# A change to a kernel

A Trainium2 kernel in raw Bass. Each change is traced through the code before it is run; then its result is given, and at the end why.

## The inputs

From the reference program:

~~~python
D_MODEL = 1024
BATCH = 1
SEQ = 512
DEPTH = 2
DEC_BATCH = 1
DEC_SEQ = 64
PAST_LEN = 512
F32 = jnp.float32
CHUNK = 64
N_EVEN = (DEPTH + 1) // 2
N_ODD = DEPTH // 2
EPS = 1e-6
A_HEADS = 4
A_DK = D_MODEL // A_HEADS
A_DV = D_MODEL // A_HEADS
A_QK = A_HEADS * A_DK
A_W = A_HEADS * A_DV
B_HEADS = 4
B_DK = D_MODEL // B_HEADS
B_DV = D_MODEL // B_HEADS
B_QK = B_HEADS * B_DK
B_W = B_HEADS * B_DV
ROPE_BASE = 10000.0
C_HEADS = 4
C_DK = D_MODEL // 2 // C_HEADS
C_DV = D_MODEL // C_HEADS
C_QK = C_HEADS * C_DK
C_W = C_HEADS * C_DV
C_RANK = 16
C_TAU = 16.0
D_DK = 128
D_DV = 128
D_HEADS = D_MODEL // D_DK
D_QK = D_HEADS * D_DK
D_W = D_HEADS * D_DV
CONV_W = 4
CONV_CH = 2 * D_QK + D_W
EVEN_IN = 2 * A_QK + 2 * A_W + 2 * B_QK + B_W + A_W + B_W + 2 * A_HEADS
ODD_IN = 2 * C_QK + C_W + C_RANK + 2 * D_QK + D_W + 2 * D_HEADS + C_W + D_W
kernel_name = 'hybrid_stream_mlstm_ret_gla_gdn'
~~~

The reference program's inputs, by name, type and shape:

~~~text
x_prompt: float32 [1, 512, 1024]
x_sample: float32 [1, 64, 1024]
c_prompt: float32 [1, 1024]
c_sample: float32 [1, 1024]
state_mlstm_C: float32 [1, 1, 4, 256, 256]
state_mlstm_n: float32 [1, 1, 4, 256]
state_mlstm_m: float32 [1, 1, 4]
state_ret: float32 [1, 1, 4, 256, 256]
state_gla: float32 [1, 1, 4, 128, 256]
state_gdn: float32 [1, 1, 8, 128, 128]
cache_gdn_conv: float32 [1, 1, 3, 3072]
w_ada: float32 [2, 1024, 3072]
b_ada: float32 [2, 3072]
g_pre: float32 [2, 1024]
g_post: float32 [2, 1024]
w_in_even: float32 [1, 1024, 9224]
b_if_even: float32 [1, 8]
g_head_even: float32 [1, 2048]
w_out_even: float32 [1, 2048, 1024]
w_in_odd: float32 [1, 1024, 7200]
w_a2: float32 [1, 16, 512]
b_a2: float32 [1, 512]
conv_w: float32 [1, 4, 3072]
a_log: float32 [1, 8]
dt_bias: float32 [1, 8]
g_head_odd: float32 [1, 2048]
w_out_odd: float32 [1, 2048, 1024]
~~~

## The kernel

This version passes the check below. Parts that the changes do not touch are left out, as marked.

~~~python
from contextlib import ExitStack
import numpy as np
import concourse.bass as bass
from concourse import mybir
F32 = mybir.dt.float32
F32R = mybir.dt.float32r
U32 = mybir.dt.uint32
ACT = mybir.ActivationFunctionType
ALU = mybir.AluOpType
AX = mybir.AxisListType
P = 128
D = 1024
KT = D // P
SEQ, DEC = 512, 64
TOK = SEQ + DEC
HALF = TOK // 2
PT = SEQ // P
T = PT + 1
PAD = 2
EPS = 1e-6
NEG = -1e30
EVEN_H, GLA_H, GDN_H = 4, 4, 8
RANK = 16
LEVELS = (2, 8, 32)
COND = [0] * PT + [1]
def rows(t):
    return P if t < PT else DEC
def array_rows(t):
    return P if t < PT else DEC + PAD
def cols(t):
    return slice(t * P, t * P + rows(t))
# ... lines 32 to 53 left out
    where, at = {}, 0
# ... lines 55 to 60 left out
        self.sem, self.per, self.first = sem, per, first
    def done(self, turn, k):
        return self.sem, turn * self.per + (self.first + k + 1)
    def before(self, turn, k):
        return self.sem, turn * self.per + (self.first + k)
class Link:
    def __init__(self, eng, step, turn=0):
        self.eng, self.step, self.turn, self.k = eng, step, turn, 0
    def __call__(self, ins, n=1):
        ins.then_inc(self.step.sem, 1)
        self.eng.wait_ge(*self.step.done(self.turn, self.k))
        self.k += 1
    def close(self):
        assert self.k == self.step.per, (self.k, self.step.per)
class Phase:
    def __init__(self, nc, M, name, first=0):
        self.nc, self.M, self.name, self.first, self.ctx, self.counters, self.led = nc, M, name, first, ExitStack(), [], 0
# ... lines 78 to 90 left out
    def sb(self, name, shape, dt=F32):
        return self.ctx.enter_context(self.nc.sbuf_tensor(f"{self.name}_{name}", shape, dt))
# ... lines 93 to 106 left out
        last = pe.matmul(out, a, b, start=(n == 0), stop=(n == len(pairs) - 1))
    return last
def split_matmul(pe, out, w, x, first, last):
# ... lines 110 to 126 stand in the diff
QUARTER = D // 4
class FirstLoads:
    def __init__(self, ph, M, IN, phase):
        name, self.at = FIRST_TILES[phase]
# ... lines 131 to 147 left out
class Front:
    def __init__(self, nc, ph, M, IN, ada_at):
        self.M, self.IN = M, IN
        sb = ph.sb
        rest = M["negM"][:].rearrange("p h t -> p (h t)")
        self.vec = rest[:, 0:P]
# ... lines 154 to 182 left out
    def sp_first(self, sp):
        M, IN = self.M, self.IN
# ... lines 185 to 195 left out
    def sp_second(self, sp):
        M, IN = self.M, self.IN
# ... lines 198 to 200 left out
    def act(self, act, high_qk):
        M, IN, PS = self.M, self.IN, self.M["ps"]
        vec, conv = self.vec, self.conv_rows
        for src, at, n in ((IN["c_prompt"][0], 0, 8), (IN["c_sample"][0], 8, 8), (IN["g_pre"].rearrange("l n -> (l n)"), 16, 16),
                           (IN["g_head_even"][0], 32, 16), (IN["g_head_odd"][0], 48, 16), (IN["b_a2"][0], 64, 4),
                           (IN["b_ada"].rearrange("l n -> (l n)"), 68, 48)):
            act.dma_start(vec[at:at + n, :], src.rearrange("(r c) -> r c", c=P)).then_inc(self.rows_loaded.sem, 16)
        for src, at, n in ((IN["conv_w"][0].rearrange("j n -> (j n)"), 0, 96), (IN["g_post"].rearrange("l n -> (l n)"), 96, 16)):
# ... lines 209 to 228 left out
                act.activation(self.tc, M["vec"][:, 0:16], ACT.Tanh, scale=0.5).then_inc(self.tanh_done.sem, 1)
# ... lines 230 to 251 left out
        M = self.M
# ... lines 253 to 259 left out
            pool.tensor_tensor(self.rs[0:R, t:t + 1], self.ms[0:R, t:t + 1], M.c("half", R), ALU.pow).then_inc(self.rstd.sem, 1)
# ... lines 261 to 265 left out
        M, PS = self.M, self.M["ps"]
# ... lines 267 to 302 left out
        M, PS = self.M, self.M["ps"]
# ... lines 304 to 318 left out
        M, PS, vec = self.M, self.M["ps"], self.M["vec"]
# ... lines 320 to 375 left out
class MemoryGates:
    def __init__(self, ph, M, IN, OUT, front):
        sb, H = ph.sb, EVEN_H
        self.M, self.IN, self.OUT, self.front = M, IN, OUT, front
# ... lines 380 to 382 left out
        self.col, self.bro, self.arg = sb("gate_cols", [P, 3, T, H]), sb("gate_broadcast", [P, 2, T, H]), sb("gate_args", [P, 4, T, H])
        s = ph.fresh
        self.loaded, self.taken, self.cleared = s("gate_rows_loaded", 16 * 3), s("gate_rows_taken", 4), s("gate_cleared", 2)
        self.S = {n: s("gate_ls_" + n) for n in ("abs", "exp", "plus", "log")}
        self.step = s("gate_step", 3 + 2 * T)
        self.columns, self.neg_ready, self.neg_stored, self.neg_loaded = (
            s("gate_columns_copied", 3), s("neg_M_ready"), s("neg_M_stored", 16), s("neg_M_loaded", 16))
        self.rows_ready, self.cols_psum, self.args_ready, self.exps = s("gate_rows_ready"), s("gate_cols_psum"), s("gate_args_ready", 4), s("gate_exps")
        self.m_stored = s("m_stored", 32)
        self.ucol = s("ucol_ready")
    def sp_load(self, sp):
        IN, H = self.IN, EVEN_H
# ... lines 395 to 398 left out
        M, H = self.M, EVEN_H
# ... lines 400 to 411 left out
        for half in range(2):
# ... lines 413 to 425 left out
        act.activation(self.b, self.a, ACT.Exp, scale=-1.0).then_inc(self.S["exp"].sem, 1)
    def dve_plus(self, dve):
        dve.wait_ge(*self.S["exp"].done(0, 0))
        dve.tensor_scalar(self.b, self.b, 1.0, None, ALU.add).then_inc(self.S["plus"].sem, 1)
    def act_log(self, act):
        act.wait_ge(*self.S["plus"].done(0, 0))
        act.activation(self.a, self.b, ACT.Ln).then_inc(self.S["log"].sem, 1)
    def dve_cumulate(self, dve):
        M, H, step = self.M, EVEN_H, self.step
# ... lines 435 to 438 left out
            last = dve.tensor_tensor_scan(self.b[:, cols(t)], M.c("ones", H, rows(t)), self.f[:, cols(t)], 0.0, ALU.mult, ALU.add)
# ... lines 440 to 443 left out
        M, H, step, mprev = self.M, EVEN_H, self.step, self.mprev
# ... lines 445 to 463 left out
    def pe_columns(self, pe):
        M, H, PS = self.M, EVEN_H, self.M["ps"]
        pe.wait_ge(*self.rows_ready.done(0, 0))
        for n, r in enumerate((self.g, self.a, self.b)):
            for t in range(T):
                at = (n * T + t) * H
                pe.transpose(PS[5][0:rows(t), at:at + H], r[:, cols(t)], M.c("ident", H, H))
        for n, r in enumerate((self.mp_rows, self.me_rows)):
            at = (3 + n) * T * H
            last = pe.matmul(PS[5][:, at:at + T * H], M.c("ones", H), r[:].rearrange("p t h -> p (t h)"), start=True, stop=True)
        last.then_inc(self.cols_psum.sem, 1)
    def dve_columns(self, dve):
        M, H, bank, col, bro, arg = self.M, EVEN_H, self.M["ps"][5], self.col, self.bro, self.arg
        dve.wait_ge(*self.cols_psum.done(0, 0))
        dve.wait_ge(*self.cleared.done(0, 1))
        src = bank[:, 0:3 * T * H].rearrange("p (n t h) -> p n t h", n=3, t=T)
        dve.tensor_copy(col[:, :, 0:PT, :], src[:, :, 0:PT, :]).then_inc(self.columns.sem, 1)
        dve.tensor_copy(col[0:DEC, :, PT, :], src[0:DEC, :, PT, :]).then_inc(self.columns.sem, 1)
        dve.tensor_copy(bro[:].rearrange("p n t h -> p (n t h)"), bank[:, 3 * T * H:5 * T * H]).then_inc(self.columns.sem, 1)
        dve.wait_ge(*self.columns.done(0, 2))
        dve.tensor_copy(M["ucol"][:], col[:, 0]).then_inc(self.ucol.sem, 1)
        dve.tensor_tensor(arg[:, 0], bro[:, 0], col[:, 1], ALU.subtract).then_inc(self.args_ready.sem, 1)
        dve.tensor_tensor(arg[:, 1], col[:, 0], bro[:, 1], ALU.subtract).then_inc(self.args_ready.sem, 1)
        dve.tensor_tensor(arg[:, 2], bro[:, 0], bro[:, 1], ALU.subtract).then_inc(self.args_ready.sem, 1)
        dve.tensor_scalar(arg[:, 3], col[:, 2], -1.0, None, ALU.mult).then_inc(self.args_ready.sem, 1)
        dve.wait_ge(*self.ucol.done(0, 0))
        dve.wait_ge(*self.exps.done(0, 0))
        dve.wait_ge(*self.neg_loaded.done(0, 15))
    def act_columns(self, act):
        M = self.M
# ... lines 494 to 496 left out
    dve.scalar_tensor_tensor(a, x, -1.0, x, ALU.mult, ALU.max).then_inc(S["abs"].sem, 1)
class LaterModulation:
    def __init__(self, ph, M, IN, kind, acc, more, more_free):
        self.M, self.IN, self.kind, self.acc, self.more_free = M, IN, kind, acc, more_free
        tail = M["x"][:].rearrange("p t d -> p (t d)")[:, 4 * D:5 * D].rearrange("p (a c) -> p a c", a=2)
# ... lines 502 to 505 left out
        self.made, self.step = ph.fresh("modulation_made", 8), ph.fresh("modulation_step", 12)
# ... lines 507 to 522 left out
        M = self.M
# ... lines 524 to 535 left out
        M = self.M
# ... lines 537 to 544 left out
        M = self.M
# ... lines 546 to 552 left out
        dve.tensor_copy(out.rearrange("p a c m -> p (a c m)"), M["ps"][7][:, 256:264]).then_inc(self.total.sem, 1)
    def dve_finish(self, dve, h):
        M, vec, conv = self.M, self.M["vec"], self.M["conv"]
# ... lines 556 to 577 left out
class DeltaGates:
    def __init__(self, nc, ph, M, IN):
        sb, sig, H = ph.sb, ph.counter, GDN_H
        self.M, self.IN, self.H = M, IN, H
# ... lines 582 to 585 left out
        self.col, self.bro = sb("gate_cols", [P, 2, T, H]), sb("gate_broadcast", [P, T, H])
        self.arg = sb("gate_args", [P, 5, T, H])
# ... lines 588 to 591 left out
        self.step = OneShot(nc, ph, "gate_step")
# ... lines 593 to 601 left out
    def dve_abs(self, dve):
# ... lines 603 to 611 left out
    def dve_plus(self, dve):
# ... lines 613 to 617 left out
    def dve_decay(self, dve):
# ... lines 619 to 624 left out
    def dve_rows(self, dve):
        M, H, gi, rows_g = self.M, self.H, self.gi, self.grow
        dve.wait_ge(self.step.sem, 2)
        for t in range(T):
            last = dve.tensor_tensor_scan(rows_g[:, 0, cols(t)], M.c("ones", H, rows(t)), gi[:, 0, cols(t)], 0.0, ALU.mult, ALU.add)
        last.then_inc(self.step.sem, 1)
    def dve_ends(self, dve):
        M, H, gi, rows_g = self.M, self.H, self.gi, self.grow
        dve.wait_ge(self.step.sem, 3)
        dve.tensor_tensor(rows_g[:, 1, :], rows_g[:, 0, :], gi[:, 1, :], ALU.add)
        for t in range(T):
            end = t * P + rows(t) - 1
# ... lines 637 to 643 stand in the diff
                at = (n * T + t) * H
                pe.transpose(bank[0:rows(t), at:at + H], r[:, cols(t)], M.c("ident", H, H))
# ... lines 646 to 652 stand in the diff
        dve.tensor_copy(col[:, :, 0:PT, :], src[:, :, 0:PT, :])
        dve.tensor_copy(col[0:DEC, :, PT, :], src[0:DEC, :, PT, :])
        dve.tensor_copy(bro[:].rearrange("p t h -> p (t h)"), bank[:, 2 * T * H:3 * T * H]).then_inc(self.step.sem, 1)
        dve.wait_ge(self.step.sem, 4)
        dve.tensor_copy(M["Gcol"][:], col[:, 0])
        dve.tensor_copy(arg[:, 0], col[:, 0])
        dve.tensor_tensor(arg[:, 1], col[:, 0], col[:, 1], ALU.add)
        dve.tensor_copy(arg[:, 2], col[:, 1])
        dve.tensor_tensor(arg[:, 3], bro[:], col[:, 0], ALU.subtract)
        dve.tensor_copy(arg[:, 4], bro[:]).then_inc(self.args_ready.sem, 1)
        dve.wait_ge(self.exps.sem, 1)
        dve.tensor_scalar(M["gcols"][:, 2], M["gcols"][:, 2], 0.5, None, ALU.mult).then_inc(self.beta.sem, 1)
    def act_args(self, act):
        act.wait_ge(self.args_ready.sem, 1)
        act.activation(self.M["gcols"][:], self.arg[:], ACT.Exp).then_inc(self.exps.sem, 1)
class OneShot:
    def __init__(self, nc, ph, name):
        self.sem = nc.alloc_semaphore(f"{ph.name}_{name}")
        ph.counters.append(self)
def heads(nc, M, IN, OUT, kind):
    H, DV = 4, 256
    DT = {"A": 2, "B": 2, "C": 1}[kind]
# ... lines 675 to 682 stand in the diff
    S_in = IN[{"A": "state_mlstm_C", "B": "state_ret", "C": "state_gla"}[kind]][0, 0]
    pS = OUT[{"A": "pC", "B": "pret", "C": "pgla"}[kind]][0, 0]
    sS = OUT[{"A": "sC", "B": "sret", "C": "sgla"}[kind]][0, 0]
# ... lines 686 to 688 left out
    QS = (P if kind == "C" else DV) ** -0.5
    PS = M["ps"]
    with Phase(nc, M, {"A": "mlstm", "B": "retention", "C": "gla"}[kind], first=1) as ph:
        sb, sig = ph.sb, ph.counter
# ... lines 693 to 695 left out
        if kind == "C":
            chain = DeltaGates(nc, ph, M, IN)
        place = M["x"][:].rearrange("p t d -> p (t d)")
        rqk, rv = (place[:, i * 2 * D:(i + 1) * 2 * D].rearrange("p (a k c) -> p a k c", a=2, k=KT) for i in range(2))
        qkh, qkl = M["w_high"], M["w_low"]
        v_at = nc.sbuf_base
        vh, vl = (sb(n, [P, KT, NG + DV], F32R) for n in ("w_v_high", "w_v_low"))
        if kind == "A":
            front = Front(nc, ph, M, IN, v_at)
            chain = MemoryGates(ph, M, IN, OUT, front)
        later = None
        if kind in "AB":
# ... lines 708 to 712 left out
        qk = sb("qkT", [P, CT, TOK + PAD]) if kind == "B" else M["gT"][:].rearrange("p a t -> p (a t)")[
# ... lines 714 to 725 left out
        if kind == "A":
            E, arg = sb("E", [P, P]), sb("E_arg", [P, P])
            logit_ready, decay_ready = sig("logit_ready", T), sig("decay_ready", T)
        if kind in "BC":
            raw = sb("qkT_raw", [P, CT, TOK]) if kind == "B" else M["gT"][:, 12:12 + CT, :]
        if kind == "B":
            ra, rb = M["negM"][:, 0, :], M["negM"][:, 1, :]
        if kind == "C":
            wa = sb("w_a2", [RANK, P])
            la, lb, lc, bT = (sb(n, [P, TOK]) for n in ("ls_x", "ls_a", "ls_b", "cum_a"))
            ends = sb("block_ends", [P, 3, T])
            eend = sb("block_exps", [P, 3, T])
            Sc = sb("state_scaled", [P, DV])
# ... lines 739 to 749 stand in the diff
        sl = sig("state_loaded", 32 if kind == "A" else 16)
        p_st, s_st = led("prompt_state_stored", 32 if kind == "A" else 16), led("sample_state_stored", 32 if kind == "A" else 16)
        qk_psum, qk_copied, qk_ready = sig("qk_psum", NP, lead=NP), led("qk_copied", NP), sig("qk_ready")
# ... lines 753 to 755 left out
        (gates_used, v_psum, v_copied, kw_ready, intra_copied, state_psum, state_ready, g_ready, gT_psum, gT_copied) = (
            led(n, T) for n in ("gates_used", "v_psum", "v_copied", "kw_ready", "intra_copied", "state_psum", "state_ready",
                                "g_ready", "gT_psum", "gT_copied"))
        num_ready = led("num_ready", PT)
# ... lines 760 to 774 stand in the diff
            act.wait_ge(*wql[ct % 2].done(h, 16 * (ct // 2) + 15))
            qk_slot_free(act, h, ct)
            act.activation(qkh[:, ct % 2], rqk[:, ct % 2], ACT.Copy).then_inc(qk_high.sem, 1)
        def low_qk(dve, h, ct):
# ... lines 779 to 782 left out
            dve.tensor_tensor(qkl[:, ct % 2], rqk[:, ct % 2], qkh[:, ct % 2].bitcast(F32), ALU.subtract).then_inc(qk_low.sem, 1)
# ... lines 784 to 788 left out
        def low_v(dve, h, c):
            if c < 2:
                dve.wait_ge(*v_psum.before(h, 0))
            dve.wait_ge(*v_high.done(h, c))
            dve.tensor_tensor(vl[:, :, c * P:(c + 1) * P], rv[:, c % 2], vh[:, :, c * P:(c + 1) * P].bitcast(F32), ALU.subtract
                              ).then_inc(v_low.sem, 1)
        with nc.Block() as block:
            @block.sync
            def _(sp):
                def load_qk(h, ct):
                    c0 = q0 + ct * P if ct < DT else k0 + (ct - DT) * P
                    sp.dma_start(rqk[:, ct % 2], w_in[:, :, bass.ds(h * (DT * P) + c0, P)]).then_inc(wql[ct % 2].sem, 16)
                def load_v(h, c):
                    c0 = (gates0 + [v0])[c // 2] + c % 2 * P
                    sp.wait_ge(*(v_low.done(h, c - 2) if c >= 2 else v_low.before(h, 0)))
# ... lines 804 to 812 stand in the diff
                        sp.wait_ge(*qk_low.done(h, ct - 2))
                        load_qk(h, ct)
                    if later:
                        later.sp_load(sp, h, True)
                    for c in range(early, NC):
                        load_v(h, c)
                    if ahead is not None:
                        for ct in range(2):
                            sp.wait_ge(*qk_low.done(h, CT - 2 + ct))
                            load_qk(ahead, ct)
                    if kind == "A" and isinstance(h, int) and h == 0:
                        chain.sp_store(sp)
                    if kind != "A" and isinstance(h, int) and h == 0:
                        store_gates(M, sp, 0 if kind == "B" else 1)
                    if later:
                        later.sp_load(sp, h, False)
# ... lines 829 to 832 left out
                    front.sp_second(sp)
# ... lines 834 to 839 stand in the diff
                if kind == "C":
                    turn(1, 2)
                    chain.sp_store(sp)
# ... lines 843 to 845 left out
                sp.wait_ge(*qk_low.done(H - 1, CT - 1))
# ... lines 847 to 875 left out
                        pool.tensor_tensor(sm[0:R, 5:6], sm[0:R, 4:5], M.c("half", R), ALU.pow).then_inc(rstd_ready.sem, 1)
# ... lines 877 to 879 left out
            def _(pe):
                def turn_g(h, t):
                    pe.wait_ge(*g_ready.done(h, t))
                    pe.wait_ge(*gT_copied.before(h, t))
                    pe.sem_inc(M.passed, 1)
                    n = array_rows(t)
                    for d in range(2):
                        last = pe.transpose(PS[7][:, d * P:d * P + n], g[0:n, d * P:(d + 1) * P], M.c("ident", n, n))
# ... lines 888 to 917 stand in the diff
                            for k in range(KT):
                                pair = M["hT_pair"][:, k, :]
                                pe.matmul(PS[bank][:, 0:n], pair, vl[:, k, c0:c0 + n], start=(k == 0), stop=False)
# ... lines 921 to 930 left out
                    def project_v(t):
                        pe.wait_ge(*v_copied.before(h, t))
                        project(t, NG, DV, 3).then_inc(v_psum.sem, 1)
                    for t in range(T):
                        R, cs, n, vt = rows(t), cols(t), array_rows(t), v if t < PT else v_sample
                        at = slice(t * P, t * P + n)
                        if t == 0:
                            pe.wait_ge(*v_low.done(h, NG // P - 1))
# ... lines 939 to 945 stand in the diff
                        else:
                            project_v(t)
                        pe.wait_ge(*kw_ready.before(h, t))
                        matmul_chain(pe, PS[4][0:n, 0:R], [(qk[:, DT + d, at], qk[:, d, cs]) for d in range(DT)])
# ... lines 950 to 955 stand in the diff
                            pe.wait_ge(*num_ready.before(h, t - 1))
                            pe.wait_ge(*(sl.done(h, sl.per - 1) if t == PT else state_ready.before(h, t)))
# ... lines 958 to 968 left out
                        pe.wait_ge(*(nS_ready if kind == "C" else state_ready).before(h, t))
                        pe.sem_inc(M.passed, 1)
# ... lines 971 to 973 left out
                        if t:
# ... lines 975 to 1009 stand in the diff
                            if after[c] == n:
# ... lines 1011 to 1024 left out
                    for t in range(T):
# ... lines 1026 to 1029 left out
                        def tanh_gates():
# ... lines 1031 to 1035 left out
                                act.wait_ge(*gates_summed.done(h, 0))
                            act.activation(th[0:R, :], gs[:] if t == PT else PS[2][0:R, 0:NG], ACT.Tanh, scale=0.5
# ... lines 1038 to 1047 stand in the diff
                        act.wait_ge(*g_ready.before(h, t))
# ... lines 1049 to 1057 left out
                        if t in (1, 2):
                            high_qk(act, ahead, t - 1)
                            if ahead is None and kind in "AC":
                                qk_slot_free(act, H, t - 1)
# ... lines 1062 to 1067 stand in the diff
                            st = M.states_stored if kind == "A" and ahead is None else (p_st, s_st)[i].sem
                            act.dma_start((pS, sS)[i][bass.ds(h, 1)].rearrange("a (d p) v -> p (a d) v", p=P),
# ... lines 1070 to 1089 left out
            def _(dve):
                dve.memset(v_sample[:], 0.0).then_inc(cleared.sem, 1)
                if kind != "A":
                    dve.memset(qk[:, :, TOK:], 0.0).then_inc(cleared.sem, 1)
# ... lines 1094 to 1096 left out
                    dve.memset(v_sample[0:DEC, DV:NV], 1.0)
# ... lines 1098 to 1105 stand in the diff
                        done.append(h)
# ... lines 1107 to 1121 left out
                    elif kind == "B":
                        for i in range(2):
# ... lines 1124 to 1134 left out
                            dve.wait_ge(*qk_copied.done(h, 4 * i + 3))
                            x1, x2 = raw[:, 2 * i, :], raw[:, 2 * i + 1, :]
                            for a, b, out, op in ((x1, x2, 0, ALU.subtract), (x2, x1, 1, ALU.add)):
# ... lines 1138 to 1141 left out
                                    last.then_inc(qk_ready.sem, 1)
# ... lines 1143 to 1170 stand in the diff
                        dve.tensor_tensor(qk[:, 1, 0:TOK], raw[:, 1, :], lc[:], ALU.mult).then_inc(qk_ready.sem, 1)
                    for t in range(T):
                        R, cs = rows(t), cols(t)
                        S = St[t // PT]
# ... lines 1175 to 1207 left out
                        if t:
                            dve.wait_ge(*state_ready.before(h, t))
                        if kind == "C" and 0 < t < PT:
# ... lines 1211 to 1216 stand in the diff
                        dve.scalar_tensor_tensor(zs[0:R, :], th[0:R, NG - DV:NG], 1.0, gate_in, ALU.add, ALU.mult
# ... lines 1218 to 1223 stand in the diff
                            dve.wait_ge(*nS_ready.done(h, t))
                            if t == 0:
                                dve.tensor_copy(S[:, 0, :], nS[:]).then_inc(state_ready.sem, 1)
                            else:
                                dve.scalar_tensor_tensor(S[:, 0, :], S[:, 0, :], eend[:, 2, t:t + 1], nS[:], ALU.mult, ALU.add
                                                         ).then_inc(state_ready.sem, 1)
# ... lines 1230 to 1277 left out
                        if t in (1, 2):
                            low_qk(dve, ahead, t - 1)
                            if ahead is None and kind in "AC":
                                qk_slot_free(dve, H, t - 1)
# ... lines 1282 to 1292 stand in the diff
                elif kind == "B":
                    dve.sem_inc(qk_low.sem, 2)
# ... lines 1295 to 1297 left out
                if lead:
                    turn(0, 1, True)
                if kind == "C":
                    turn(1, 2)
                    chain.dve_columns(dve)
                with dve.Fori(2 if kind == "C" else lead, H - 1) as h:
                    turn(h, h + 1)
                turn(H - 1, None)
def gdn_heads(nc, M, IN, OUT):
    H = GDN_H
    NL = len(LEVELS)
    W = 3 + SEQ + 3 + DEC
    C = W - 3
    S0 = SEQ + 3
    PS = M["ps"]
# ... lines 1313 to 1319 left out
    with Phase(nc, M, "gdn", first=1) as ph:
        sb, sig = ph.sb, ph.counter
# ... lines 1322 to 1332 left out
        E = sb("E", [P, 2, TOK])
# ... lines 1334 to 1361 left out
        led.update(proj_psum=8, gT_copied=T)
# ... lines 1363 to 1373 left out
        def bank(n, t, width=DEC):
# ... lines 1375 to 1388 left out
        def project(pe, h, a, b):
            for i in range(a, b) if h is not None else ():
# ... lines 1391 to 1396 left out
                to = slice(half * HALF, (half + 1) * HALF)
# ... lines 1398 to 1447 left out
        def convolve(dve, h, ct, j0=0, j1=4):
# ... lines 1449 to 1481 left out
        def turn_g(pe, h, t):
            pe.wait_ge(*s["g_ready"].done(h, t))
            pe.wait_ge(*s["gT_copied"].before(h, t))
            pe.sem_inc(M.passed, 1)
            n = array_rows(t)
            pe.transpose(gT_bank(t, n), g[0:n, :], M.c("ident", n, n)).then_inc(s["gT_psum"].sem, 1)
# ... lines 1488 to 1802 left out
                    dve.tensor_copy(S[:], PS[4][:, 0:P]).then_inc(s["state_ready"].sem, 1)
# ... lines 1804 to 1806 left out
                                             ).then_inc(s["state_ready"].sem, 1)
# ... lines 1808 to 1846 left out
                pool.tensor_tensor(sm[0:R, t % 2, 2:3], sm[0:R, t % 2, 1:2], M.c("half", R), ALU.pow).then_inc(s["rstd_ready"].sem, 1)
# ... lines 1848 to 1934 left out
    H = GDN_H
    RANKS, ALPHA, BETA = 0, 32, 64
    PS = M["ps"]
# ... lines 1938 to 1944 left out
        sb, sig = ph.sb, ph.counter
# ... lines 1946 to 1949 left out
        raw = sb("w_raw", [P, 2, 4, QUARTER])
# ... lines 1951 to 1957 left out
        sq, half = sb("squares", [P, QUARTER]), sb("sample_half", [DEC, QUARTER])
# ... lines 1959 to 2051 left out
                    pool.tensor_tensor(rstd[0:R, t:t + 1], mean[0:R, t:t + 1], M.c("half", R), ALU.pow).then_inc(rstd_sig.sem, 1)
# ... lines 2053 to 2198 left out
                        act.activation(M["a1T"][0:RANK, to], PS[half_][RANKS:RANKS + RANK, 0:HALF], ACT.Copy).then_inc(gates_copied.sem, 1)
# ... lines 2200 to 2306 left out
    def c(self, name, n=P, m=None):
        a, b = self.at[name]
        return self["const"][0:n, a:(b if m is None else a + m)]
def build(nc, IN, OUT, at):
    with ExitStack() as ctx:
        def sb(name, shape):
            return ctx.enter_context(nc.sbuf_tensor(name, shape, F32))
        M = Memory()
        M.at = at
        M.left = []
        M.passed = ctx.enter_context(nc.semaphore("passed"))
        M.const_loaded = ctx.enter_context(nc.semaphore("const_loaded"))
        M.gates_stored = ctx.enter_context(nc.semaphore("gates_stored"))
        M.states_stored = ctx.enter_context(nc.semaphore("states_stored"))
# ... lines 2321 to 2339 left out
        def first_weights(layer, l):
            M["w_high"], M["w_low"] = (layer.enter_context(nc.sbuf_tensor(f"w_{n}{l}", [P, 2, KT, P], F32R)) for n in ("high", "low"))
# ... lines 2342 to 2388 left out
~~~

## The check

Each version is built for the chip and then run in the instruction-level simulator with its race detector on. The run must end, and the outputs must be finite and agree with the reference within bounds. A version can fail by a data race, a semaphore race, a deadlock, NaN or inf, wrong values, a read of memory that it has not written, or a refusal by the build. The simulator fills memory that was never written with NaN and refuses most reads of bytes that still belong to an earlier tile.

## Change 1, to the kernel above

~~~diff
--- before.py
+++ after.py
@@ -110,17 +110,6 @@
     pe.matmul(out, w[0], x[1], start=first, stop=False)
     pe.matmul(out, w[1], x[0], start=False, stop=False)
     return pe.matmul(out, w[0], x[0], start=False, stop=last)
-def log_sigmoid(act, dve, x, a, b, out, S, turn=0):
-    if dve is not None:
-        dve.scalar_tensor_tensor(a, x, -1.0, x, ALU.mult, ALU.max).then_inc(S["abs"].sem, 1)
-        dve.wait_ge(*S["exp"].done(turn, 0))
-        dve.tensor_scalar(b, b, 1.0, None, ALU.add).then_inc(S["plus"].sem, 1)
-        dve.wait_ge(*S["log"].done(turn, 0))
-        return dve.scalar_tensor_tensor(out, x, 0.0, a, ALU.min, ALU.subtract)
-    act.wait_ge(*S["abs"].done(turn, 0))
-    act.activation(b, a, ACT.Exp, scale=-1.0).then_inc(S["exp"].sem, 1)
-    act.wait_ge(*S["plus"].done(turn, 0))
-    act.activation(a, b, ACT.Ln).then_inc(S["log"].sem, 1)
 FIRST_TILES = {"retention": ("w_in_even", (4 * D, 4 * D + P)), "gla": ("w_in_odd", (0, 512)),
                "gdn": ("w_in_odd", tuple(2 * D + RANK + i * D for i in range(3)) + (6 * D + RANK + 2 * GDN_H,)),
                "output0": ("w_out_even", (0,)), "output1": ("w_out_odd", (0,))}
@@ -637,7 +626,7 @@
             last = dve.tensor_scalar(self.ge_rows[:, t, :], M.c("diag8", H)[:, 0:H], rows_g[:, 0, end:end + 1], None, ALU.mult)
         last.then_inc(self.rows_ready.sem, 1)
     def pe_columns(self, pe):
-        M, H, bank = self.M, self.H, self.M["ps"][5]
+        M, H, bank = self.M, self.H, self.M["ps"][6][:, 2 * P:4 * P]
         pe.wait_ge(self.rows_ready.sem, 1)
         for n, r in enumerate((self.grow[:, 0, :], self.gi[:, 1, :])):
             for t in range(T):
@@ -646,7 +635,7 @@
         pe.matmul(bank[:, 2 * T * H:3 * T * H], M.c("ones", H), self.ge_rows[:].rearrange("p t h -> p (t h)"),
                   start=True, stop=True).then_inc(self.cols_psum.sem, 1)
     def dve_columns(self, dve):
-        M, H, bank, col, bro, arg = self.M, self.H, self.M["ps"][5], self.col, self.bro, self.arg
+        M, H, bank, col, bro, arg = self.M, self.H, self.M["ps"][6][:, 2 * P:4 * P], self.col, self.bro, self.arg
         dve.wait_ge(self.cols_psum.sem, 1)
         dve.wait_ge(self.cleared.sem, 1)
         src = bank[:, 0:2 * T * H].rearrange("p (n t h) -> p n t h", n=2, t=T)
@@ -675,8 +664,8 @@
     NV = DV + 1 if kind == "A" else DV
     NG = 2 * DV if kind == "A" else DV
     CT = 2 * DT
-    NA = 2 if kind == "C" else 0
-    NP = NA + 2 * CT
+    NP = 2 * CT
+    PROJ = (1, 5) if kind == "C" else (0, 1)
     w_in = IN["w_in_odd" if kind == "C" else "w_in_even"][0].rearrange("(k p) n -> p k n", p=P)
     q0, k0, v0 = {"A": (0, D, 2 * D), "B": (4 * D, 5 * D, 6 * D), "C": (0, 512, D)}[kind]
     gates0 = {"A": [3 * D, 7 * D], "B": [8 * D], "C": [5 * D + 32]}[kind]
@@ -739,11 +728,12 @@
             nS = sb("state_new", [P, DV])
             wal = sig("w_a2_loaded", 16)
             Lg = {n: sig("ls_" + n) for n in ("abs", "exp", "plus", "log")}
-            shifted, exps, b_ready = sig("b_shifted"), sig("b_exps", 3), sig("b_ready")
+            ls_psum, ls_copied = sig("ls_psum", 2), sig("ls_copied", 2)
+            shifted, exps, eend_ready = sig("b_shifted"), sig("b_exps", 2), sig("block_exps")
             sc_ready, nS_ready = sig("state_scaled_ready", PT), led("state_new_ready", T)
         first = FirstLoads(ph, M, IN, {"A": "retention", "B": "output0", "C": "gdn"}[kind])
         NC = (NG + DV) // P
-        after = {"A": (0, 2, 2, 4, 4, 6), "B": (0, 2, 4, 6), "C": (1, 2, 3, 4)}[kind]
+        after = {"A": (0, 2, 2, 4, 4, 6), "B": (0, 2, 4, 6), "C": (0, 1, 2, 3)}[kind]
         wql = [sig(f"w_qk_loaded{i}", 16 * CT // 2) for i in range(2)]
         wvl = [sig(f"w_v_loaded{i}", 16 * NC // 2) for i in range(2)]
         qk_high, qk_low, v_high, v_low = sig("w_qk_split_high", CT), sig("w_qk_split_low", CT), sig("w_v_split_high", NC), led("w_v_split_low", NC)
@@ -760,15 +750,15 @@
         v_half, gates_half, gates_summed = sig("sample_v_half"), sig("sample_gates_half"), sig("sample_gates_summed")
         if kind == "A":
             den, hg_ready = sig("den_step", 4 * T), led("h_gated_ready", T)
-        NL = {"A": 0, "B": 11, "C": 5}[kind]
+        NL = {"A": 0, "B": 11, "C": 4}[kind]
         lk = sig("vector_step", NL)
         def q_side(t):
             return slice(0, DT), cols(t)
         def qk_slot_free(eng, h, ct):
             if ct >= 2:
-                eng.wait_ge(*qk_psum.done(h, NA + 2 * (ct - 2) + 1))
+                eng.wait_ge(*qk_psum.done(h, 2 * (ct - 2) + 1))
             else:
-                eng.wait_ge(*qk_psum.done(h - 1, NA + 2 * (CT - 2 + ct) + 1))
+                eng.wait_ge(*qk_psum.done(h - 1, 2 * (CT - 2 + ct) + 1))
         def high_qk(act, h, ct):
             if h is None:
                 return
@@ -804,9 +794,9 @@
                     sp.dma_start(rv[:, c % 2], w_in[:, :, bass.ds(h * DV + c0, P)]).then_inc(wvl[c % 2].sem, 16)
                 def turn(h, ahead):
                     early = 2 if kind != "A" and isinstance(h, int) and h == 0 else 0
-                    if kind == "C":
-                        sp.wait_ge(*qk_psum.before(h, 0))
-                        sp.dma_start(wa[:], IN["w_a2"][0][:, bass.ds(h * P, P)]).then_inc(wal.sem, 16)
+                    if kind == "C" and ahead is not None:
+                        sp.wait_ge(*ls_psum.done(h, 1))
+                        sp.dma_start(wa[:], IN["w_a2"][0][:, bass.ds(ahead * P, P)]).then_inc(wal.sem, 16)
                     for c in range(early):
                         load_v(h, c)
                     for ct in range(2, CT):
@@ -834,6 +824,8 @@
                 else:
                     for ct in range(2):
                         sp.sem_inc(wql[ct].sem, 16)
+                if kind == "C":
+                    sp.dma_start(wa[:], IN["w_a2"][0][:, 0:P]).then_inc(wal.sem, 16)
                 if lead:
                     chain.sp_load(sp)
                 turn(0, 1)
@@ -888,30 +880,31 @@
                     if later and t == PT - 1:
                         later.pe_total(pe, h)
                     last.then_inc(gT_psum.sem, 1)
-                def turn(h, previous):
-                    pe.wait_ge(*(nS_ready if kind == "C" else state_ready).before(h, 0))
-                    if kind == "C":
+                def turn(h, previous, ahead=None):
+                    def project_decay(h):
                         pe.wait_ge(*wal.done(h, 15))
+                        pe.sem_inc(M.passed, 1)
                         for n in range(2):
-                            pe.wait_ge(*qk_copied.before(h, 0))
-                            pe.matmul(PS[n][:, 0:HALF], wa[:], M["a1T"][0:RANK, n * HALF:(n + 1) * HALF],
-                                      start=True, stop=True).then_inc(qk_psum.sem, 1)
-                        if previous is not None:
-                            turn_g(previous, T - 1)
+                            pe.matmul(PS[PROJ[n]][:, 0:HALF], wa[:], M["a1T"][0:RANK, n * HALF:(n + 1) * HALF],
+                                      start=True, stop=True).then_inc(ls_psum.sem, 1)
+                    if kind != "C":
+                        pe.wait_ge(*state_ready.before(h, 0))
+                    elif previous is None:
+                        project_decay(h)
                     for ct in range(CT):
                         pe.wait_ge(*qk_low.done(h, ct))
                         if kind == "A" and previous is None and ct == 0:
                             front.pe_projections(pe, (qkh[:, 0], qkl[:, 0]), qk_psum)
                             continue
                         for half in range(2):
-                            n = NA + 2 * ct + half
-                            pe.wait_ge(*(qk_copied.done(h, n - 2) if n >= 2 else qk_copied.before(h, 0)))
+                            n = 2 * ct + half
+                            pe.wait_ge(*(qk_copied.done(h, n - 2) if n >= 2 else ls_copied.done(h, n) if kind == "C" else qk_copied.before(h, 0)))
                             to = slice(half * HALF, (half + 1) * HALF)
                             for k in range(KT):
-                                last = split_matmul(pe, PS[half][:, 0:HALF], (qkh[:, ct % 2, k, :], qkl[:, ct % 2, k, :]),
+                                last = split_matmul(pe, PS[PROJ[half]][:, 0:HALF], (qkh[:, ct % 2, k, :], qkl[:, ct % 2, k, :]),
                                                     (M["hT_high"][:, k, to], M["hT_low"][:, k, to]), k == 0, k == KT - 1)
                             last.then_inc(qk_psum.sem, 1)
-                        if kind != "C" and ct == 0 and previous is not None:
+                        if ct == 0 and previous is not None:
                             turn_g(previous, T - 1)
                     def project(t, c0, n, bank):
                         if t == PT:
@@ -939,7 +932,8 @@
                         if t == 0:
                             project_gates(t)
                             pe.wait_ge(*v_low.done(h, NC - 1))
-                            project_v(t)
+                            if kind != "C":
+                                project_v(t)
                             if kind == "A" and previous is None:
                                 chain.pe_columns(pe)
                             pe.wait_ge(*(qk_copied.done(h, NP - 1) if kind == "A" else qk_ready.done(h, 0)))
@@ -950,6 +944,11 @@
                         for d in range(DT):
                             last = pe.transpose(PS[4][0:n, (d + 1) * P:(d + 2) * P], qk[:, DT + d, at], M.c("ident", P, P))
                         last.then_inc(scores_psum.sem, 1)
+                        if t == 0 and kind == "C":
+                            if ahead is not None:
+                                pe.wait_ge(*qk_copied.done(h, NP - 1))
+                                project_decay(ahead)
+                            project_v(t)
                         if t:
                             project_gates(t)
                         if t and kind != "C":
@@ -975,35 +974,55 @@
                             turn_g(h, t - 1)
                 if kind == "A":
                     front.pe(pe)
-                turn(0, None)
+                turn(0, None, 1)
                 if kind == "C":
-                    turn(1, 0)
+                    turn(1, 0, 2)
                     chain.pe_columns(pe)
-                with pe.Fori(2 if kind == "C" else 1, H) as h:
-                    turn(h, h - 1)
+                    turn(2, 1, 3)
+                    turn(3, 2)
+                else:
+                    with pe.Fori(1, H) as h:
+                        turn(h, h - 1)
                 turn_g(H - 1, T - 1)
             @block.scalar
             def _(act):
+                def take_decay(h):
+                    for n in range(2):
+                        act.wait_ge(*ls_psum.done(h, n))
+                        act.sem_inc(M.passed, 1)
+                        act.activation(la[:, n * HALF:(n + 1) * HALF], PS[PROJ[n]][:, 0:HALF], ACT.Identity,
+                                       bias=M["vec"][:, bass.ds(h + 64, 1)]).then_inc(ls_copied.sem, 1)
+                def decay_exp(h):
+                    act.wait_ge(*Lg["abs"].done(h, 0))
+                    act.activation(lc[:], lb[:], ACT.Exp, scale=-1.0).then_inc(Lg["exp"].sem, 1)
+                def decay_log(h):
+                    act.wait_ge(*Lg["plus"].done(h, 0))
+                    act.activation(lb[:], lc[:], ACT.Ln).then_inc(Lg["log"].sem, 1)
+                def decay_factors(h):
+                    act.wait_ge(*shifted.done(h, 0))
+                    act.activation(lb[:], la[:], ACT.Exp).then_inc(exps.sem, 1)
+                    act.activation(lc[:], la[:], ACT.Exp, scale=-1.0).then_inc(exps.sem, 1)
+                def block_factors(h):
+                    act.wait_ge(*shifted.done(h, 0))
+                    act.wait_ge(*state_ready.before(h, 0))
+                    act.activation(eend[:], ends[:], ACT.Exp).then_inc(eend_ready.sem, 1)
                 def turn(h, ahead, gates=False):
+                    if kind == "C" and isinstance(h, int) and h == 0:
+                        take_decay(h)
+                        decay_exp(h)
+                        decay_log(h)
+                    elif kind == "C":
+                        block_factors(h)
                     for n in range(NP):
-                        ct, half = (n - NA) // 2, n % 2
+                        ct, half = n // 2, n % 2
                         act.wait_ge(*qk_psum.done(h, n))
                         to = slice(half * HALF, (half + 1) * HALF)
-                        if n < NA:
-                            act.sem_inc(M.passed, 1)
-                            act.activation(la[:, to], PS[half][:, 0:HALF], ACT.Identity, bias=M["vec"][:, bass.ds(h + 64, 1)]
-                                           ).then_inc(qk_copied.sem, 1)
-                            if n == NA - 1:
-                                log_sigmoid(act, None, None, lb[:], lc[:], None, Lg, h)
-                        else:
-                            scale = QS if (ct >= DT) == (kind == "A") else 1.0
-                            act.activation((qk if kind == "A" else raw)[:, ct, to], PS[half][:, 0:HALF], ACT.Copy,
-                                           scale=scale).then_inc(qk_copied.sem, 1)
-                        if kind == "C" and n == NA + 1:
-                            act.wait_ge(*shifted.done(h, 0))
-                            act.activation(lb[:], la[:], ACT.Exp).then_inc(exps.sem, 1)
-                            act.activation(lc[:], la[:], ACT.Exp, scale=-1.0).then_inc(exps.sem, 1)
-                            act.activation(eend[:], ends[:], ACT.Exp).then_inc(exps.sem, 1)
+                        scale = QS if (ct >= DT) == (kind == "A") else 1.0
+                        act.activation((qk if kind == "A" else raw)[:, ct, to], PS[PROJ[half]][:, 0:HALF], ACT.Copy,
+                                       scale=scale).then_inc(qk_copied.sem, 1)
+                        if kind == "C" and n == 1 and isinstance(h, int) and h == 0:
+                            decay_factors(h)
+                            block_factors(h)
                         if half == 1 and 2 <= ct + 2 < CT:
                             high_qk(act, h, ct + 2)
                         for c in range(NC):
@@ -1038,10 +1057,14 @@
                                            ).then_inc(tanh_done.sem, 1)
                         if t == 0:
                             tanh_gates()
+                            if kind == "C" and ahead is not None:
+                                take_decay(ahead)
                         act.wait_ge(*v_psum.done(h, t))
                         act.wait_ge(*state_psum.before(h, t))
                         act.activation((v_sample if t == PT else v)[0:R, 0:DV], PS[3][P - R if t == PT else 0:P, 0:DV], ACT.Copy
                                        ).then_inc(v_half.sem if t == PT else v_copied.sem, 1)
+                        if kind == "C" and ahead is not None and t in (0, 1):
+                            (decay_exp, decay_log)[t](ahead)
                         if t:
                             tanh_gates()
                         act.wait_ge(*nums_psum.done(h, t))
@@ -1062,6 +1085,8 @@
                                 first.act_split(act, qkh, t - 1)
                         if kind == "C" and gates and t < 3:
                             (chain.act_take, chain.act_exp, chain.act_log)[t](act)
+                        if kind == "C" and ahead is not None and t == PT - 1:
+                            decay_factors(ahead)
                         if t >= PT - 1:
                             i = t - PT + 1
                             act.wait_ge(*state_ready.done(h, t))
@@ -1098,8 +1123,37 @@
                 if kind == "C":
                     dve.memset(sT[:], 0.0).then_inc(filled.sem, 1)
                     dve.wait_ge(*filled.done(0, 0))
+                def decay_abs(h):
+                    dve.wait_ge(*ls_copied.done(h, 1))
+                    dve.scalar_tensor_tensor(lb[:], la[:], -1.0, la[:], ALU.mult, ALU.max).then_inc(Lg["abs"].sem, 1)
+                def decay_plus(h):
+                    dve.wait_ge(*Lg["exp"].done(h, 0))
+                    dve.tensor_scalar(lc[:], lc[:], 1.0, None, ALU.add).then_inc(Lg["plus"].sem, 1)
+                def decay_log(h, link):
+                    dve.wait_ge(*Lg["log"].done(h, 0))
+                    link(dve.scalar_tensor_tensor(la[:], la[:], 0.0, lb[:], ALU.min, ALU.subtract))
+                    link(dve.tensor_scalar(la[:], la[:], 1.0 / 16.0, None, ALU.mult))
+                def decay_sums(h, link):
+                    for t in range(T):
+                        last = dve.tensor_tensor_scan(bT[:, cols(t)], M.c("ones")[:, 0:rows(t)], la[:, cols(t)], 0.0,
+                                                      ALU.mult, ALU.add)
+                    link(last)
+                def decay_shift(h, link):
+                    if not (isinstance(h, int) and h == 0):
+                        dve.wait_ge(*eend_ready.done(h - 1, 0))
+                    full = bT[:, 0:SEQ].rearrange("p (t c) -> p t c", t=PT)
+                    tail = bT[:, SEQ:TOK].rearrange("p (t c) -> p t c", t=1)
+                    for at, b, n in ((slice(0, PT), full, P), (slice(PT, T), tail, DEC)):
+                        mid, end = (b[:, :, i - 1:i].rearrange("p t c -> p (t c)") for i in (n // 2, n))
+                        dve.tensor_copy(ends[:, 0, at], mid)
+                        dve.tensor_copy(ends[:, 2, at], end)
+                        last = dve.tensor_tensor(ends[:, 1, at], end, mid, ALU.subtract)
+                    link(last)
+                    for t in range(T):
+                        last = dve.tensor_scalar(la[:, cols(t)], bT[:, cols(t)], ends[:, 0, t:t + 1], None, ALU.subtract)
+                    last.then_inc(shifted.sem, 1)
                 def turn(h, ahead, gates=False):
-                    link = Link(dve, lk, h)
+                    link = Link(dve, lk, h if kind != "C" else ahead)
                     done = []
                     def later_step(h):
                         later.dve_step(dve, h, len(done))
@@ -1143,28 +1197,21 @@
                                 else:
                                     link(last)
                     elif kind == "C":
-                        dve.wait_ge(*qk_copied.done(h, NA - 1))
-                        link(log_sigmoid(None, dve, la[:], lb[:], lc[:], la[:], Lg, h))
-                        low_v(dve, h, 0)
-                        link(dve.tensor_scalar(la[:], la[:], 1.0 / 16.0, None, ALU.mult))
-                        low_v(dve, h, 1)
-                        for t in range(T):
-                            last = dve.tensor_tensor_scan(bT[:, cols(t)], M.c("ones")[:, 0:rows(t)], la[:, cols(t)], 0.0,
-                                                          ALU.mult, ALU.add)
-                        link(last)
-                        for t in range(T):
-                            mid = t * P + rows(t) // 2 - 1
-                            end = t * P + rows(t) - 1
-                            dve.tensor_copy(ends[:, 0, t:t + 1], bT[:, mid:mid + 1])
-                            dve.tensor_copy(ends[:, 2, t:t + 1], bT[:, end:end + 1])
-                            last = dve.tensor_scalar(ends[:, 1, t:t + 1], bT[:, end:end + 1], bT[:, mid:mid + 1], None, ALU.subtract)
-                        link(last)
-                        for t in range(T):
-                            last = dve.tensor_scalar(la[:, cols(t)], bT[:, cols(t)], ends[:, 0, t:t + 1], None, ALU.subtract)
-                        last.then_inc(shifted.sem, 1)
-                        dve.wait_ge(*exps.done(h, 2))
-                        dve.wait_ge(*qk_copied.done(h, NA + 1))
-                        link(dve.tensor_tensor(qk[:, 0, 0:TOK], raw[:, 0, :], lb[:], ALU.mult))
+                        if isinstance(h, int) and h == 0:
+                            first_link = Link(dve, lk, h)
+                            decay_abs(h)
+                            decay_plus(h)
+                            low_v(dve, h, 0)
+                            decay_log(h, first_link)
+                            decay_sums(h, first_link)
+                            decay_shift(h, first_link)
+                            low_v(dve, h, 1)
+                        else:
+                            low_v(dve, h, 0)
+                            low_v(dve, h, 1)
+                        dve.wait_ge(*exps.done(h, 1))
+                        dve.wait_ge(*qk_copied.done(h, 1))
+                        dve.tensor_tensor(qk[:, 0, 0:TOK], raw[:, 0, :], lb[:], ALU.mult)
                         for c in range(2, NC):
                             low_v(dve, h, c)
                         dve.wait_ge(*qk_copied.done(h, NP - 1))
@@ -1211,6 +1258,17 @@
                             dve.tensor_scalar(Sc[:], S[:, 0, :], eend[:, 0, t:t + 1], None, ALU.mult).then_inc(sc_ready.sem, 1)
                         if later and t and t < PT:
                             later_step(h)
+                        if kind == "C" and t == 0:
+                            dve.wait_ge(*eend_ready.done(h, 0))
+                        if kind == "C" and ahead is not None:
+                            if t == 0:
+                                decay_abs(ahead)
+                            elif t == 1:
+                                decay_log(ahead, link)
+                            elif t == 2:
+                                decay_sums(ahead, link)
+                            elif t == 3:
+                                decay_shift(ahead, link)
                         dve.wait_ge(*tanh_done.done(h, t))
                         dve.wait_ge(*g_ready.before(h, t))
                         gate_in = gs[:, NG - DV:NG] if t == PT else PS[2][0:R, NG - DV:NG]
@@ -1218,6 +1276,8 @@
                                                  ).then_inc(gates_used.sem, 1)
                         if later and t == 0:
                             later_step(h)
+                        if kind == "C" and t == 0 and ahead is not None:
+                            decay_plus(ahead)
                         dve.wait_ge(*state_psum.done(h, t))
                         if kind == "C":
                             dve.tensor_scalar(nS[:], PS[0][:, 0:NV], eend[:, 1, t:t + 1], None, ALU.mult).then_inc(nS_ready.sem, 1)
@@ -1282,11 +1342,12 @@
                                 first.dve_split(dve, qkl, qkh, t - 1)
                         if kind == "B" and t == PT - 1:
                             later_step(h)
-                        if kind == "C" and gates and t < PT:
-                            (chain.dve_abs, chain.dve_plus, chain.dve_decay, chain.dve_rows)[t](dve)
-                        if kind == "C" and t == 0 and isinstance(h, int) and h == 1:
-                            chain.dve_ends(dve)
-                    link.close()
+                        if kind == "C" and gates and t < PT - 1:
+                            (chain.dve_abs, chain.dve_plus, chain.dve_decay)[t](dve)
+                        if kind == "C" and t < 2 and isinstance(h, int) and h == 1:
+                            (chain.dve_rows, chain.dve_ends)[t](dve)
+                    if kind != "C" or ahead is not None:
+                        link.close()
                 if kind == "A":
                     front.dve(dve, lambda ct: low_qk(dve, 0, ct))
                     dve.memset(qk[:, :, TOK:], 0.0).then_inc(cleared.sem, 1)
~~~

### Trace

1. Hunks in order.
 - `log_sigmoid` is deleted.
 - DeltaGates columns move from `PS[5]` to `PS[6][:, 2*P:4*P]`.
 - `NA` goes and `NP = 2*CT`. For C, `PROJ = (1, 5)`, so the projections leave bank 0.
 - New semaphores: `ls_psum`, `ls_copied`, `eend_ready`. `exps` falls to 2 per head, `NL` to 4, `after` to (0,1,2,3).
 - SP loads `wa` one head ahead.
 - PE gets `project_decay`, called at head 0 and at t = 0 for `ahead`. C's `project_v(0)` moves behind the scores, and PE's loop is unrolled to turns 0 to 3.
 - ACT and DVE decay steps move into t = 0..3 of the preceding head.
 - `dve_rows` and `dve_ends` move to head 1, t = 0 and 1.

2. Deleted names. The printed callers of `log_sigmoid` were C's ACT and DVE branches, and both are replaced. The printed uses of `NA` (slot test, ACT loop, DVE waits, PE index) are all rewritten. For C, CT = 2 and NP = 4. `qk_slot_free` takes ct 0 and 1 to `done(h-1, 1)` and `done(h-1, 3)`, the second halves of those chunks.

3. Column region: 3*T*H = 3*5*8 = 120 fp32, inside the 256 of the slice. PE writes it and DVE reads it through the same expression, so shape and name agree.

4. `wa`. SP loads head 0 with +16, and PE waits `wal.done(0, 15)` = 16 relative to the start. SP turn 0 waits `ls_psum.done(0, 1)` before overwriting `wa` with head 1. PE wants head 1 at t = 0 of turn 0, and SP issues that load at the top of its turn 0. A middle trip: `wa` for 3 waits `ls_psum.done(2, 1)`, made in PE turn 1. On the last turn `ahead` is None, so SP loads nothing and PE turn 3 projects nothing. Each in-flight load is consumed before the next is issued, so DMA increments do not mix.

5. Banks 1 and 5. Is a decay projection overwritten before it is copied? PE waits `ls_copied.done(h, n)` for n = 0 and 1, then `qk_copied.done(h, n - 2)` for n = 2 and 3. Before the ahead projection it waits `qk_copied.done(h, NP - 1)`. Within the printed users each reuse is closed. Other C users of bank 5 are unprinted. The earlier column writes put bank 5 at the end of turn 1 behind only `rows_ready`, which suggests nothing there was still being read.

6. Bank 0. The turn-start `nS_ready.before(h, 0)` is gone for C, but the projections no longer use bank 0. The state product keeps `pe.wait_ge(*(nS_ready if kind == "C" else state_ready).before(h, t))`.

7. t = 0 cycle test.
 - PE: gates, scores, decay(ahead), v.
 - ACT: tanh, `take_decay`, v copy, `decay_exp`.
 - DVE: `decay_abs` waits `ls_copied`, then z waits tanh, then `decay_plus` waits exp.
 - Each wait is fed by something earlier on the other queues. The v copy precedes `decay_exp`, so PE's state product is not blocked by it.
 - At t = 1, ACT `decay_log` needs plus from t = 0; it stands before `tanh_gates`, and DVE waits log before tanh. No printed cycle.

8. t = 3 and the next head. DVE `decay_shift(ahead)` waits `eend_ready.done(ahead - 1, 0)`, which ACT raised at the start of the present turn (head 0: after n = 1). ACT `decay_factors(ahead)` then waits `shifted`. `block_factors(h)` waits `state_ready.before(h, 0)`, so all readers of the old `eend` are done before it is rewritten. The first use, at t = 0, is behind `dve.wait_ge(*eend_ready.done(h, 0))`.

9. la, lb, lc. DVE reads lb and lc of head h for `qk` before it issues `decay_abs(ahead)`, which overwrites lb. ACT overwrites lc only after `Lg["abs"]`. ACT overwrites la at t = 0 after its own exponentials of head h, behind `ls_psum` and so behind PE's wait on `qk_ready`. `exps.done(h, 1)` matches two exponentials a head.

10. Link counts. `decay_log` gives 2, `decay_sums` 1, `decay_shift` 1: four, equal to `NL`. `first_link` fills turn 0; `link` takes turns 1, 2 and 3. On the last head the link is built with None, never called, and close is skipped. The dropped link on the first `qk` product guarded nothing that the second DVE product reads; the other product supplies `qk_ready`, as the last of the run.

11. Head 0 on ACT and DVE. ACT reaches n = 0, copies, splits v chunk 0; at n = 1 it waits `shifted`. DVE needs only chunk 0 before the shift, and chunk 1 after it. `after` = (0, 1, 2, 3) fits.

12. Strided ends: i = 64 gives column 63 of each block, and i = 32 and 64 give 31 and 63 of the tail, as before. `rearrange("p t c -> p (t c)")` merges a step of 128 with a dim of size 1. Whether the builder accepts that merge is unprinted; the size-1 dim makes the pattern [128, 4] well defined. `ends[:, 1]` = end - mid reads only bT.

13. Chain timing. `dve_rows` waits step 2, raised by turn 0's third step, and `dve_ends` waits 3. `rows_ready` rises at head 1, t = 1, while PE waits for it only after turn 1. No stall.

14. Bank 6 at the end of turn 1. PE issues `chain.pe_columns` behind `rows_ready`. If the numerators sit in `PS[6][:, 0:256]`, their t = 4 read could still run while PE writes columns 256 and up. The Trainium skill's PSUM page makes same bank and quadrant a collision even for disjoint columns. PE's last printed waits concern t = 3 (`nS_ready.before`, `turn_g(h, t - 1)`). The numerator bank and any wait in the left-out lines are unprinted, so this stays open. On the other side, PE cannot reach turn 2's numerators until DVE, past `dve_columns`, has given `qk_ready`.

15. Weighing. Counts, ahead-of-time order and buffer reuse close. The riskiest access is the column write into bank 6, where no printed line proves either a conflict or an order; next is the strided merge. The riskiest new write whose closing lines are printed is the ahead projection into banks 1 and 5, closed by `pe.wait_ge(*qk_copied.done(h, NP - 1))` and `ls_copied.done(h, n)`. A pass is forecast, with a PSUM bank conflict as the main alternative.

Verdict before the run: it passes the check (chance of passing: 62 in 100).

### Result

The version failed with a data race.

~~~text
PsumBankConflict: PSUM bank conflict (core 0): Activation READ(bank6) and the earlier PE WRITE(bank6) both use PSUM bank 6, partitions 0-31, and nothing orders them: the earlier instruction is PE instruction #5679 and engine Activation is only synchronized with PE instructions through #5665.
Prior Instruction I-8737 :  PE Matmult out=[dt.float32@bank6_set+336:[[512, 128], [1, 40]]] in=[dt.float32@gla_ge_rows_set:[[40, 8], [1, 40]], dt.float32@const_set+128:[[2897, 8], [1, 128]]] start_tensor_calc=True stop_tensor_calc=True tile_size=(32, 128) tile_position=(0, 0)  update:S[gla_gate_cols_psum]++1
Current Instruction I-9843 : ACT Activation wait:S[gla_g_ready]>=10 out=[dt.float32@gla_intra_set:[[256, 64], [1, 256]]] in=[dt.float32@bank6_set:[[512, 64], [1, 256]], 0, 1, 0] func=ActivationFunctionType.Copy  update:S[gla_intra_copied]++1
~~~

## Trying a fix

Step 14 found it: PE #5679 is the `ones` matmul at bank 6 column 256 + 80 = 336. The 64-partition ACT read is head 1's t = 4 numerator copy, still ordered only through #5665. PE needs `intra_copied.done(1, T - 1)` before writing columns.

~~~diff
--- before.py
+++ after.py
@@ -978,4 +978,5 @@
                 if kind == "C":
                     turn(1, 0, 2)
+                    pe.wait_ge(*intra_copied.done(1, T - 1))
                     chain.pe_columns(pe)
                     turn(2, 1, 3)
~~~

The named copy raises `gla_intra_copied`, so the wait puts all column writes behind it. No printed line makes that copy need later PE work; head 1's numerators and `turn_g(1, 3)` are already issued. Head 2's first increment follows the wait, so the count is safe. The remaining risks are a left-out DVE reader of bank 6, a hidden user of bank 5 and a later conflict; these weigh less than the closed fault. Chance of passing: 85 in 100.

The patched version passed the check.

The pass confirms that waiting for head 1's last `intra_copied` increment cures the conflict; the feared left-out bank readers caused no failure (the patched version was not run on a chip). The scratch stays in bank 6, as the change placed it. Given up is an overlap: PE's column writes, and head 2's projections queued behind them, can no longer run beside that copy. No other printed place shows the same slip.

## Why change 1 failed

Two engines that use one PSUM bank in one quadrant need an order between them, even on disjoint columns; the rule is from the Trainium skill's PSUM page. `rows_ready` and `cols_psum` order PE and DVE, and neither covers ACT's copy. Before the change, the columns went to `PS[5]`, a bank apart from the numerators, and needed no such order.

On a chip, overlapping accesses raise `PSUM_COLLISION` and may corrupt the read, by that page; not run.

The trace in hindsight. Step 14 named the fault and left it undecided: "The numerator bank and any wait in the left-out lines are unprinted, so this stays open". Step 15 still forecast a pass, with the conflict as the main alternative. The bank was close to derivable: printed lines put state in 0, projections in 1 and 5, gates in 2, v in 3, scores in 4 and g transposes in 7, which leaves 6 for the numerators.

Step 14 also noted `turn_g(h, t - 1)` but did not compare its `g_ready.done(h, t - 1)` with ACT's printed `act.wait_ge(*g_ready.before(h, t))` at t = 4. Both are the same count, so one event releases both engines and gives no order between PE and the copy.

Step 5 inferred the safety of bank 5 from the earlier column writes there; the conclusion held, but the step did not ask what their separate bank had protected. The strided merge left open in step 12 stays in the patched version, so it is not a fault.

To carry over. When a PSUM scratch area moves into another bank, list the reads and writes of that bank by other engines in the same quadrants, and find an order between each of them and the scratch's own writes and reads, both before and after. Between two engines, unused columns of a bank give no safety within the same quadrant.
